# Last-layer ending: per-slot gate for the two summed experts, mixed-row gating moved from GpSimd to VectorE, and PE accumulation and final-gain load reordered

A Trainium2 kernel in raw Bass, reviewed for correctness before it was run.

## The reference

~~~python
import jax
import jax.numpy as jnp
from jax import lax
import numpy as np
D_MODEL = 1024
BATCH = 1
SEQ = 128
DEPTH = 2
DEC_BATCH = 1
DEC_SEQ = 256
PAST_LEN = 128
GRID_W = 64
N_HEADS_NA = 8
HEAD_DIM_NA = 64
WIN_H = 8
WIN_W = 16
N_HEADS_MLA = 8
QK_NOPE_DIM = 64
QK_ROPE_DIM = 32
V_HEAD_DIM = 64
Q_LORA_RANK = 256
KV_LORA_RANK = 128
D_NA = N_HEADS_NA * HEAD_DIM_NA
D_MLA = N_HEADS_MLA * V_HEAD_DIM
D_MIX = D_NA + D_MLA
PROJ_SPLITS = (D_NA, 2 * D_NA, 3 * D_NA, 3 * D_NA + Q_LORA_RANK, 3 * D_NA + Q_LORA_RANK + KV_LORA_RANK)
D_IN_PROJ = 3 * D_NA + Q_LORA_RANK + KV_LORA_RANK + QK_ROPE_DIM
N_EXPERTS = 16
N_EXPERT_GROUPS = 4
EXPERTS_PER_GROUP = N_EXPERTS // N_EXPERT_GROUPS
GROUP_SCORE_K = 2
TOP_K = 2
D_EXPERT = 512
ROPE_THETA = 10000.0
RMS_EPS = 1e-6
Q_BLOCK = 128
NA_SCALE = HEAD_DIM_NA ** -0.5
MLA_SCALE = (QK_NOPE_DIM + QK_ROPE_DIM) ** -0.5
kernel_name = 'natten_mla_grouped_moe_prefix_dit'
def _rms_norm(x, g):
    xf = x.astype(jnp.float32)
    y = xf * lax.rsqrt(jnp.mean(xf * xf, axis=-1, keepdims=True) + RMS_EPS)
    return (y * g.astype(jnp.float32)).astype(x.dtype)
def _modulation(cond, w_ada, b_ada):
    return jnp.split(jax.nn.silu(cond) @ w_ada + b_ada, 6, axis=-1)
def _modulate(x, g, shift, scale):
    return _rms_norm(x, g) * (1 + scale) + shift
def _axial_rope(x, rows, cols):
    half = QK_ROPE_DIM // 2
    freqs = 1.0 / (ROPE_THETA ** (jnp.arange(0, half, 2, dtype=jnp.float32) / half))
    def rot(xa, pos):
        ang = pos.astype(jnp.float32)[:, None] * freqs
        cos = jnp.cos(ang)[None, :, None, :]
        sin = jnp.sin(ang)[None, :, None, :]
        x1, x2 = jnp.split(xa.astype(jnp.float32), 2, axis=-1)
        return jnp.concatenate([x1 * cos - x2 * sin, x2 * cos + x1 * sin], axis=-1).astype(xa.dtype)
    return jnp.concatenate([rot(x[..., :half], rows), rot(x[..., half:], cols)], axis=-1)
def _block_attention(q, k, v, scale):
    b, lq, h, dk = q.shape
    qb = jnp.moveaxis(q.reshape(b, lq // Q_BLOCK, Q_BLOCK, h, dk), 1, 0)
    def one(qblk):
        s = jnp.einsum('bqhd,bkhd->bhqk', qblk, k).astype(jnp.float32) * scale
        p = jax.nn.softmax(s, axis=-1).astype(v.dtype)
        return jnp.einsum('bhqk,bkhd->bqhd', p, v)
    o = lax.map(one, qb)
    return jnp.moveaxis(o, 0, 1).reshape(b, lq, h, v.shape[-1])
def _neighbourhood_attention(q, k, v, k_ctx, v_ctx, rpb):
    b, s, h, d = q.shape
    rows = s // GRID_W
    kh = min(WIN_H, rows)
    ncb = GRID_W // WIN_W
    band = 2 * WIN_W
    qg = q.reshape(b, rows, ncb, WIN_W, h, d)
    kg = k.reshape(b, rows, GRID_W, h, d)
    vg = v.reshape(b, rows, GRID_W, h, d)
    col_start = jnp.clip(jnp.arange(ncb) * WIN_W - WIN_W // 2, 0, GRID_W - band)
    col_idx = col_start[:, None] + jnp.arange(band)
    q_col = jnp.arange(GRID_W).reshape(ncb, WIN_W)
    win_start = jnp.clip(q_col - WIN_W // 2, 0, GRID_W - WIN_W)
    key_col = col_idx[:, None, :]
    col_mask = (key_col >= win_start[..., None]) & (key_col < win_start[..., None] + WIN_W)
    col_off = jnp.clip(key_col - q_col[..., None] + WIN_W - 1, 0, 2 * WIN_W - 2)
    n_win = kh * band
    def one_row(r):
        rs = jnp.clip(r - kh // 2, 0, rows - kh)
        k_band = lax.dynamic_slice_in_dim(kg, rs, kh, axis=1)[:, :, col_idx]
        v_band = lax.dynamic_slice_in_dim(vg, rs, kh, axis=1)[:, :, col_idx]
        qr = lax.dynamic_index_in_dim(qg, r, axis=1, keepdims=False)
        row_off = rs + jnp.arange(kh) - r + WIN_H - 1
        bias = rpb[:, row_off[None, None, :, None], col_off[:, :, None, :]]
        s_win = jnp.einsum('bnqhd,bknwhd->bhnqkw', qr, k_band).astype(jnp.float32) * NA_SCALE + bias.astype(jnp.float32)
        s_win = jnp.where(col_mask[:, :, None, :], s_win, -jnp.inf)
        s_ctx = jnp.einsum('bnqhd,bchd->bhnqc', qr, k_ctx).astype(jnp.float32) * NA_SCALE
        p = jax.nn.softmax(jnp.concatenate([s_win.reshape(b, h, ncb, WIN_W, n_win), s_ctx], axis=-1), axis=-1).astype(v.dtype)
        p_win = p[..., :n_win].reshape(b, h, ncb, WIN_W, kh, band)
        return (jnp.einsum('bhnqkw,bknwhd->bnqhd', p_win, v_band)
                + jnp.einsum('bhnqc,bchd->bnqhd', p[..., n_win:], v_ctx))
    o = lax.map(one_row, jnp.arange(rows))
    return jnp.moveaxis(o, 0, 1).reshape(b, s, h, d)
def _project(h, w_in, q_norm_g, w_uq, kv_norm_g):
    b, l, _ = h.shape
    q_na, k_na, v_na, cq, ckv, k_rope = jnp.split(h @ w_in, PROJ_SPLITS, axis=-1)
    heads = lambda t: t.reshape(b, l, N_HEADS_NA, HEAD_DIM_NA)
    q_mla = (_rms_norm(cq, q_norm_g) @ w_uq).reshape(b, l, N_HEADS_MLA, QK_NOPE_DIM + QK_ROPE_DIM)
    return heads(q_na), heads(k_na), heads(v_na), q_mla, _rms_norm(ckv, kv_norm_g), k_rope
def _mla_kv(ckv, k_rope, w_ukv):
    b, l, _ = ckv.shape
    kv = (ckv @ w_ukv).reshape(b, l, N_HEADS_MLA, QK_NOPE_DIM + V_HEAD_DIM)
    k_r = jnp.broadcast_to(k_rope[:, :, None, :], (b, l, N_HEADS_MLA, QK_ROPE_DIM))
    return jnp.concatenate([kv[..., :QK_NOPE_DIM], k_r], axis=-1), kv[..., QK_NOPE_DIM:]
def _grouped_moe(h, w_router, b_router, w_gate, w_up, w_down):
    shape = h.shape
    t = h.reshape(-1, shape[-1])
    n = t.shape[0]
    aff = jax.nn.sigmoid((t @ w_router).astype(jnp.float32))
    sel = (aff + b_router.astype(jnp.float32)).reshape(n, N_EXPERT_GROUPS, EXPERTS_PER_GROUP)
    group_score = lax.top_k(sel, GROUP_SCORE_K)[0].sum(-1)
    g_idx = jnp.argmax(group_score, axis=-1)
    in_group = jnp.take_along_axis(sel, g_idx[:, None, None], axis=1)[:, 0]
    _, local = lax.top_k(in_group, TOP_K)
    e_idx = g_idx[:, None] * EXPERTS_PER_GROUP + local
    w_sel = jnp.take_along_axis(aff, e_idx, axis=1)
    w_sel = w_sel / jnp.sum(w_sel, axis=-1, keepdims=True)
    gates = jnp.sum(jax.nn.one_hot(e_idx, N_EXPERTS, dtype=jnp.float32) * w_sel[..., None], axis=1)
    hid = jax.nn.silu(jnp.einsum('nd,edf->nef', t, w_gate)) * jnp.einsum('nd,edf->nef', t, w_up)
    out = jnp.einsum('nef,efd->nd', hid * gates[..., None].astype(hid.dtype), w_down)
    return out.reshape(shape)
def _context_layer(x, mod, lw):
    n1, n2, w_in, qn, w_uq, kvn, w_ukv, w_out, w_router, b_router, w_gate, w_up, w_down = lw
    sh1, sc1, g1, sh2, sc2, g2 = mod
    b, l, _ = x.shape
    q_na, k_na, v_na, q_mla, ckv, k_rope = _project(_modulate(x, n1, sh1, sc1), w_in, qn, w_uq, kvn)
    o_na = _block_attention(q_na, k_na, v_na, NA_SCALE)
    k_mla, v_mla = _mla_kv(ckv, k_rope, w_ukv)
    o_mla = _block_attention(q_mla, k_mla, v_mla, MLA_SCALE)
    o = jnp.concatenate([o_na.reshape(b, l, D_NA), o_mla.reshape(b, l, D_MLA)], axis=-1) @ w_out
    x = x + g1 * o
    x = x + g2 * _grouped_moe(_modulate(x, n2, sh2, sc2), w_router, b_router, w_gate, w_up, w_down)
    return x, (k_na, v_na, ckv, k_rope)
def _latent_layer(x, mod, lw, rpb, ctx, rows_pos, cols_pos):
    n1, n2, w_in, qn, w_uq, kvn, w_ukv, w_out, w_router, b_router, w_gate, w_up, w_down = lw
    sh1, sc1, g1, sh2, sc2, g2 = mod
    k_ctx_na, v_ctx_na, ckv_ctx, krope_ctx = ctx
    b, s, _ = x.shape
    q_na, k_na, v_na, q_mla, ckv, k_rope = _project(_modulate(x, n1, sh1, sc1), w_in, qn, w_uq, kvn)
    o_na = _neighbourhood_attention(q_na, k_na, v_na, k_ctx_na, v_ctx_na, rpb)
    q_mla = jnp.concatenate([q_mla[..., :QK_NOPE_DIM],
                             _axial_rope(q_mla[..., QK_NOPE_DIM:], rows_pos, cols_pos)], axis=-1)
    k_rope = _axial_rope(k_rope[:, :, None, :], rows_pos, cols_pos)[:, :, 0, :]
    k_lat, v_lat = _mla_kv(ckv, k_rope, w_ukv)
    k_c, v_c = _mla_kv(ckv_ctx, krope_ctx, w_ukv)
    o_mla = _block_attention(q_mla, jnp.concatenate([k_c, k_lat], axis=1),
                             jnp.concatenate([v_c, v_lat], axis=1), MLA_SCALE)
    o = jnp.concatenate([o_na.reshape(b, s, D_NA), o_mla.reshape(b, s, D_MLA)], axis=-1) @ w_out
    x = x + g1 * o
    x = x + g2 * _grouped_moe(_modulate(x, n2, sh2, sc2), w_router, b_router, w_gate, w_up, w_down)
    return x
def setup_inputs(seed: int = 0) -> dict:
    key = jax.random.key(seed)
    ks = jax.random.split(key, 25)
    nrm = lambda k, shape, scale: jax.random.normal(k, shape, jnp.float32) * scale
    gain = lambda k, shape: 1.0 + 0.05 * jax.random.normal(k, shape, jnp.float32)
    return {
        'x_prompt': nrm(ks[0], (BATCH, SEQ, D_MODEL), 1.0),
        'x_sample': nrm(ks[1], (DEC_BATCH, DEC_SEQ, D_MODEL), 1.0),
        'cache_nat_k': nrm(ks[2], (DEC_BATCH, DEPTH, PAST_LEN, N_HEADS_NA, HEAD_DIM_NA), 1.0),
        'cache_nat_v': nrm(ks[3], (DEC_BATCH, DEPTH, PAST_LEN, N_HEADS_NA, HEAD_DIM_NA), 1.0),
        'cache_mla_ckv': nrm(ks[4], (DEC_BATCH, DEPTH, PAST_LEN, KV_LORA_RANK), 1.0),
        'cache_mla_krope': nrm(ks[5], (DEC_BATCH, DEPTH, PAST_LEN, QK_ROPE_DIM), 1.0),
        'c': nrm(ks[6], (DEC_BATCH, D_MODEL), 1.0),
        'c_ctx': nrm(ks[7], (D_MODEL,), 1.0),
        'norm1_g': gain(ks[8], (DEPTH, D_MODEL)),
        'norm2_g': gain(ks[9], (DEPTH, D_MODEL)),
        'w_ada': nrm(ks[10], (DEPTH, D_MODEL, 6 * D_MODEL), 0.2 * D_MODEL ** -0.5),
        'b_ada': nrm(ks[11], (DEPTH, 6 * D_MODEL), 0.01),
        'w_in': nrm(ks[12], (DEPTH, D_MODEL, D_IN_PROJ), D_MODEL ** -0.5),
        'q_norm_g': gain(ks[13], (DEPTH, Q_LORA_RANK)),
        'w_uq': nrm(ks[14], (DEPTH, Q_LORA_RANK, N_HEADS_MLA * (QK_NOPE_DIM + QK_ROPE_DIM)), Q_LORA_RANK ** -0.5),
        'kv_norm_g': gain(ks[15], (DEPTH, KV_LORA_RANK)),
        'w_ukv': nrm(ks[16], (DEPTH, KV_LORA_RANK, N_HEADS_MLA * (QK_NOPE_DIM + V_HEAD_DIM)), KV_LORA_RANK ** -0.5),
        'rpb': nrm(ks[17], (DEPTH, N_HEADS_NA, 2 * WIN_H - 1, 2 * WIN_W - 1), 0.02),
        'w_out': nrm(ks[18], (DEPTH, D_MIX, D_MODEL), D_MIX ** -0.5),
        'w_router': nrm(ks[19], (D_MODEL, N_EXPERTS), D_MODEL ** -0.5),
        'b_router': nrm(ks[20], (N_EXPERTS,), 0.01),
        'w_gate': nrm(ks[21], (DEPTH, N_EXPERTS, D_MODEL, D_EXPERT), D_MODEL ** -0.5),
        'w_up': nrm(ks[22], (DEPTH, N_EXPERTS, D_MODEL, D_EXPERT), D_MODEL ** -0.5),
        'w_down': nrm(ks[23], (DEPTH, N_EXPERTS, D_EXPERT, D_MODEL), D_EXPERT ** -0.5),
        'final_norm_g': gain(ks[24], (D_MODEL,)),
    }
def reference(x_prompt, x_sample, cache_nat_k, cache_nat_v, cache_mla_ckv, cache_mla_krope, c, c_ctx,
              norm1_g, norm2_g, w_ada, b_ada, w_in, q_norm_g, w_uq, kv_norm_g, w_ukv, rpb, w_out,
              w_router, b_router, w_gate, w_up, w_down, final_norm_g):
    s = x_sample.shape[1]
    t = jnp.arange(s)
    rows_pos = t // GRID_W
    cols_pos = t % GRID_W
    xc = x_prompt
    xs = x_sample
    nat_k, nat_v, mla_ckv, mla_krope = [], [], [], []
    for l in range(DEPTH):
        lw = (norm1_g[l], norm2_g[l], w_in[l], q_norm_g[l], w_uq[l], kv_norm_g[l], w_ukv[l], w_out[l],
              w_router, b_router, w_gate[l], w_up[l], w_down[l])
        mod_ctx = _modulation(c_ctx, w_ada[l], b_ada[l])
        mod_lat = [m[:, None, :] for m in _modulation(c, w_ada[l], b_ada[l])]
        xc, (k_na, v_na, ckv, k_rope) = _context_layer(xc, mod_ctx, lw)
        nat_k.append(k_na)
        nat_v.append(v_na)
        mla_ckv.append(ckv)
        mla_krope.append(k_rope)
        ctx = (cache_nat_k[:, l], cache_nat_v[:, l], cache_mla_ckv[:, l], cache_mla_krope[:, l])
        xs = _latent_layer(xs, mod_lat, lw, rpb[l], ctx, rows_pos, cols_pos)
    y_prompt = _rms_norm(xc, final_norm_g)
    y_sample = _rms_norm(xs, final_norm_g)
    new_nat_k = jnp.stack(nat_k, axis=1)
    new_nat_v = jnp.stack(nat_v, axis=1)
    new_mla_ckv = jnp.stack(mla_ckv, axis=1)
    new_mla_krope = jnp.stack(mla_krope, axis=1)
    return (y_prompt, y_sample, new_nat_k, new_nat_v, new_mla_ckv, new_mla_krope)
_drawn_inputs = setup_inputs
def setup_inputs(seed=0):
    import zlib
    import numpy as np
    out = dict(_drawn_inputs(seed))
    spreads = {}
    factors = {'cache_nat_k': 4.157,
     'cache_nat_v': 3.503,
     'cache_mla_ckv': 6.019,
     'cache_mla_krope': 8.0,
     'norm2_g': 2.846,
     'b_ada': 3.522,
     'q_norm_g': 8.0,
     'w_uq': 2.919,
     'rpb': 171.599,
     'b_router': 2.803}
    for name, (base, spread) in spreads.items():
        noise = np.random.default_rng([zlib.crc32(name.encode()), seed]).standard_normal(out[name].shape)
        drawn = base * np.exp(spread * noise) if base else spread * noise
        out[name] = jnp.asarray(drawn.astype(out[name].dtype))
    for name, factor in factors.items():
        out[name] = (out[name] * factor).astype(out[name].dtype)
    return out
~~~

## The kernel before

This version passed the check below.

Parts that the change does not touch are left out, as marked.

~~~python
import numpy as np
import concourse.bass as bass
from concourse import mybir
from contextlib import ExitStack
P = 128
D = 1024
KD = D // P
CTX, LAT = 128, 256
TOK = CTX + LAT
NT = TOK // P
DEPTH = 2
HEADS, HD = 8, 64
ROPE = 32
QKD = HD + ROPE
RANK_Q, RANK_KV = 256, 128
D_NA = HEADS * HD
REST = RANK_Q + RANK_KV + ROPE
PAST = 128
GRID = 64
WIN_H, WIN_W = 8, 16
RPB_ROWS, RPB_COLS = 2 * WIN_H - 1, 2 * WIN_W - 1
E_ALL, GROUPS, E_GROUP = 16, 4, 4
F = 512
CAP, MAIN, TAIL = 96, 64, 32
SPARE = (2, 6)
FIXED = 3
BIG = 4
SORTED = E_ALL - FIXED
UNITS_E = E_ALL + sum(SPARE)
AHEAD = E_ALL
END_PLACES = (8, 9, 10, 11)
GATE_ROW_PLACE, GAIN_ROW_PLACE = 13, 14
END_BANK = (0, 4, 2)
SUM_BANK = (0, 1, 3, 4, 5, 6, 0, 1)
SUMMED = 2
LAST = (E_ALL - 2, E_ALL - 1)
RANK_AT = (5, 7, 9, 11, 3, 4, 6, 8, 10, 12, 13) + LAST
SMALL = 2048
NSMALL = 19
SPLIT = (14, 15, 17, 18)
ROUND = (12, 0, 1, 2, 3, 8, 9, 10, 11, 13, 14, 15, 16, 17, 4, 5, 6, 7, 18)
SPARE_GU, SPARE_D = ((6, 7), (8, 9)), (10, 11)
BASE_SMALL = 8
EPS = 1e-6
NA_SCALE = HD ** -0.5
MLA_SCALE = QKD ** -0.5
SEGS = ((0, CTX, 0), (CTX, TOK, 1))
ADA_EARLY = 4
IT_REST, IT_V, IT_QK, IT_KOUT, IT_KC, IT_CQT, IT_CKVT, IT_KRT = 0, 3, 6, 14, 15, 16, 18, 19
IT_QM, IT_VM, IT_KM, IT_QMT, ITEMS = 20, 26, 30, 38, 46
UNITS = 24
OUT_DMAS = 4
COND_COLS = 32
MOD_AT = 128
LOGIT_AT = 384
ADA_PIECES = 12
ADA_ROUNDS = 3
POOL_LAT = (3, 6)
POOL_XN = (7,)
C_ID, C_TRI, C_ONE, C_MASK, C_COS, C_SIN, C_FOLD, C_SUM, C_SLOT, C_E, C_SUM_LAT, C_J, C_STEP, C_IOTA, C_TOKEN, C_PLACE, C_AT, C_TIE, C_RANK, C_N = (
# ... lines 61 to 65 left out
class Steps:
    def __init__(self, eng, sem):
        self.eng, self.sem, self.n = eng, sem, 0
    def did(self, ins):
        ins.then_inc(self.sem, 1)
        self.n += 1
    def sync(self):
        self.eng.wait_ge(self.sem, self.n)
class Loads:
# ... lines 75 to 87 left out
    def at(self, key):
        return self.table[key]
    def last(self, l, place):
        return self.tenants[l, place]
def expert_order():
# ... lines 93 to 134 left out
def build(nc, a, outs, scratch, h_rows, y_rows):
    f32, i32 = mybir.dt.float32, mybir.dt.int32
    ALU, ACT, AX = mybir.AluOpType, mybir.ActivationFunctionType, mybir.AxisListType
    with ExitStack() as ctx:
        arena = ctx.enter_context(nc.sbuf_tensor("arena", [P, 53104], f32))
# ... lines 140 to 190 left out
        hidT = tiles(latent_flat[:, 6144:6528], 4)
        y_sb = [latent_flat[:, 6528 + 1024 * i:7552 + 1024 * i] for i in range(2)]
        xg = [hT_flat[:, 1024 * i:1024 * i + 1024] for i in range(2)]
        htok = [y_sb[0], y_sb[1], xg[0]]
        y_spare_sb = ring[:, 4 * SMALL:4 * SMALL + 1024]
        x_spare = latent_in[:, 0:1024]
        first_hot = tiles(latent_flat[:, 4998:5286], NT)
        second_hot = tiles(latent_flat[:, 5376:5664], NT)
        last_hot = tiles(latent_flat[:, 7552:7936], NT)
        last_low = tiles(latent_flat[:, 7936:8128], NT)
        last_sel = k_out[:, 0:TOK]
        gate_row = [wide[:, D * s:D * s + D] for s in range(2)]
        gain_row = wide[:, 2 * D:3 * D]
        end_hi = tiles(extra[:, 0:NT * D], NT)
        end_lo = tiles(extra[:, 2 * SMALL:2 * SMALL + NT * D], NT)
        y_plain = xg[0][0:MAIN, :]
        y_hi, y_lo = end_hi, end_lo
        spot_hot = tiles(latent_flat[:, 3840:4416], 2 * NT)
        unit_val = latent_flat[:, 4416:4704].rearrange("p (j w u) -> p j w u", j=2 * NT, w=2)
        above = tiles(latent_flat[:, 4704:4854], 2 * NT)
        unit_hot = tiles(latent_flat[:, 4854:4998], 2 * NT)
        consts = take(C_N)
        ident = consts[:, C_ID:C_ID + P]
        tri = consts[:, C_TRI:C_TRI + P]
        ones = consts[:, C_ONE:C_ONE + P]
        mask = consts[:, C_MASK:C_MASK + GRID]
        cos = tiles(consts[:, C_COS:C_COS + 64], 2)
        sin = tiles(consts[:, C_SIN:C_SIN + 64], 2)
        e_idx = consts[:, C_E:C_E + E_ALL]
        rank_at = consts[:, C_AT:C_AT + SORTED]
        tie = consts[:, C_TIE:C_TIE + SORTED]
# ... lines 222 to 227 left out
        fold = consts[:, C_FOLD:C_FOLD + 8].rearrange("p (g s) -> p g s", g=4)
        sum_ctx, sum_lat = consts[:, C_SUM:C_SUM + E_ALL], consts[:, C_SUM_LAT:C_SUM_LAT + E_ALL]
        w_r = tiles(take(KD * COND_COLS), KD)
        b_r = take(E_ALL)
        rows = k_out[:, 0:3 * P]
        vec = tiles(take(3 * 66), 3)
        cond_wide = tiles(take(KD * COND_COLS), KD)
        kvg = tiles(take(2 * P), 2)
        rstd = take(P)
        mod = take(96).rearrange("p (c k s) -> p c k s", c=6, k=KD)
        gain = take(32).rearrange("p (n k s) -> p n k s", n=2, k=KD)
        eps = take(1)
        stat = take(6)
        rstat = vec[:, 2, 58:64]
        neg_max = take(4)
        sums = take(8)
        rsum = take(4)
        last_w = rstat[:, 0:NT]
        rope_t = ada_rows[:, 0:256]
        part_logits = ada_rows[:, 0:TOK]
        w_rg = ada_rows[:, 0:KD * COND_COLS].rearrange("p (k s e) -> p k s e", k=KD, s=2)
        rstd_sb = tiles(k_out[:, 0:TOK], NT)
        eps_wide = vec[:, 2, 64:65]
        warm = vec[:, 2, 65:66]
        pad = bias_flat[:, 0:RPB_ROWS * GRID]
        rt = tiles(take(10 * 48), 10)
        work = take(2 * sum(SPARE) * E_ALL)
        cmp = work[:, 0:4 * 48]
        rsum_rows = tiles(work[:, 0:2 * P], 2)
        group_hot = tiles(take(12), NT)
        shift_w, shift_row = rt[:, 8, 0:2 * E_ALL], rt[:, 9, :]
# ... lines 259 to 269 left out
        ctl = ctx.enter_context(nc.sbuf_tensor("ctl", [P, 2 + sum(SPARE)], i32))
        order = ctx.enter_context(nc.sbuf_tensor("order", [P, SORTED], i32))
        row_i = ctx.enter_context(nc.sbuf_tensor("row_i", [P, 2 * UNITS_E], i32))
        psum = ctx.enter_context(nc.psum_tensor("psum", [P, 8, 512], f32))
        bank = [psum[:, b, :] for b in range(8)]
        def sem(name):
            return ctx.enter_context(nc.semaphore(name))
# ... lines 277 to 399 left out
        def y_taken(eng, q):
            l, u = divmod(q, UNITS_E)
            if not is_spare(u):
                n = (E_ALL - SUMMED) // 2 * l + u // 2
                if n:
                    eng.wait_ge(y_out[0 if u in LAST else u % 2], 16 * n)
                return
            if u > AHEAD:
# ... lines 408 to 428 left out
        def overflow(eng, owned, body):
# ... lines 430 to 437 left out
            with eng.Else():
                pass_over(eng, [(s, at, share * sum(SPARE) // SPARE[0]) for s, at, share in owned(0)])
        def overflow_last(eng, body, again):
            used = eng.value_load(ctl[0:1, 0:1], min_val=0, max_val=1)
            with eng.If(used > 0):
# ... lines 443 to 446 left out
                again()
        def end_token(t):
            return 0 if t == 0 else 1
        @block.sync
        def _(sp):
# ... lines 452 to 454 left out
            def load(key, dst, src):
                _, need, _ = loads.at(key)
                if need:
                    sp.wait_ge(slot_free, need)
                sp.dma_start(dst, src).then_inc(landed_at(key)[0], 16)
            def load_rows(key, src):
                _, need, _ = loads.at(key)
                if need:
                    sp.wait_ge(slot_free, need)
                dsts = parts(key)
                n = key_rows(key) // len(dsts)
# ... lines 466 to 483 left out
            for l in range(DEPTH):
# ... lines 485 to 518 left out
                def spare_loads(o):
                    for u in spares(o):
                        k = sp.value_load(ctl[0:1, 2 + u - AHEAD:3 + u - AHEAD], min_val=0, max_val=E_ALL - 1)
                        gate_up_weights(l, u, k)
                        down_weights(l, u, k)
                    sp.wait_ge(slot_free, freed_before(l, spares(o)[-1] + 1))
                    sp.wait_ge(y_spare[l], 16 * sum(SPARE[0:o + 1]))
                if l == DEPTH - 1:
# ... lines 527 to 529 left out
                for i in range(2):
                    sp.wait_ge(y_out[i], 16 * (E_ALL - SUMMED) // 2 * (l + 1))
                sp.wait_ge(slot_free, max(loads.last(l, p) for p in END_PLACES) + 1)
                for t in range(NT):
                    sp.dma_start(y_hi[:, t, :], y_rows.ap()[P * t:P * t + P, :]).then_inc(y_hi_in[t], 16)
                    sp.dma_start(y_lo[:, t, :], y_rows.ap()[TOK + P * t:TOK + P * t + P, :]).then_inc(y_lo_in[t], 16)
                if l + 1 < DEPTH:
                    for j in range(ADA_EARLY):
                        ada_weights(l + 1, j)
            def end_loads(again):
                for t in range(NT):
                    sp.dma_start(end_hi[:, t, :], y_rows.ap()[P * t:P * t + P, :]).then_inc(y_hi_in[t], 16)
                    sp.dma_start(end_lo[:, t, :], y_rows.ap()[TOK + P * t:TOK + P * t + P, :]).then_inc(y_lo_in[t], 16)
            def end_stores(again):
                for t in range(NT):
                    sp.wait_ge(y_ready, NT * again + t + 1)
                    dst = outs[0][0, :, :] if t == 0 else outs[1][0, P * (t - 1):P * t, :]
                    sp.dma_start(dst, end_lo[:, t, :]).then_inc(stored_y, 16)
            def spares_first(o):
                if o == 0:
                    sp.wait_ge(stored_y, 16 * NT)
                spare_loads(o)
            def end_again():
                end_loads(1)
                end_stores(1)
                sp.wait_ge(stored_y, 32 * NT)
            sp.wait_ge(slot_free, loads.last(DEPTH - 1, GAIN_ROW_PLACE) + 1)
            sp.dma_start(gain_row, a["final_norm_g"].partition_broadcast(P)).then_inc(gain_in, 16)
            for i in range(2):
                sp.wait_ge(y_out[i], 16 * (E_ALL - SUMMED) // 2 * DEPTH)
            sp.wait_ge(slot_free, max(loads.last(DEPTH - 1, p) for p in END_PLACES) + 1)
            end_loads(0)
            end_stores(0)
            sp.wait_ge(routed, DEPTH)
            overflow_last(sp, spares_first, end_again)
            sp.wait_ge(out_free, DEPTH + 1)
            sp.wait_ge(stored_y, 16 * NT)
        @block.gpsimd
        def _(pool):
            pool.sem_inc(out_free, 1)
            pool.memset(rows[:, :], 0.0).then_inc(kr_zero, 1)
            pool.wait_ge(kr_zero, 1)
            at = rows[:, 2 * P:3 * P]
            pool.dma_start(at[0:8, :], a["c_ctx"].rearrange("(r c) -> r c", c=P)).then_inc(rows_in, 16)
            pool.dma_start(at[8:16, :], a["c"][0, :].rearrange("(r c) -> r c", c=P)).then_inc(rows_in, 16)
            pool.dma_start(at[16:24, :], a["final_norm_g"].rearrange("(r c) -> r c", c=P)).then_inc(rows_in, 16)
            for l in range(DEPTH):
                at = rows[:, P * l:P * l + P]
# ... lines 578 to 589 left out
            pool.dma_start(w_r[:, :, 0:E_ALL], a["w_router"].rearrange("(k p) e -> p k e", p=P)).then_inc(router_in, 16)
            pool.dma_start(b_r, a["b_router"].partition_broadcast(P)).then_inc(router_in, 16)
            for l in range(DEPTH):
                pool.dma_start(kvg[:, l, :], a["kv_norm_g"][l, :].partition_broadcast(P)).then_inc(router_in, 16)
            pool.wait_ge(pad_in, 16)
            pool.dma_start(scratch.ap(), pad[0:16, :]).then_inc(rpb_stored, 16)
# ... lines 596 to 633 left out
            for l in range(DEPTH):
# ... lines 635 to 643 left out
                def gather(u):
# ... lines 645 to 656 left out
                    pool.indirect_dma_start(x_of(u)[0:slots_of(u), :], None, h_rows.ap(),
                                            bass.IndirectOffsetOnAxis(ap=row_i[0:slots_of(u), u:u + 1], axis=0),
                                            bounds_check=TOK - 1, oob_is_err=False).then_inc(landed, 16)
                def scatter(u):
                    q = unit_of(l, u)
# ... lines 662 to 668 left out
                    pool.indirect_dma_start(y_rows.ap(), bass.IndirectOffsetOnAxis(ap=row_i[0:slots_of(u), UNITS_E + u:UNITS_E + u + 1], axis=0),
                                            y_of(q)[0:slots_of(u), :], None,
                                            bounds_check=2 * TOK - 1, oob_is_err=False).then_inc(taken, 16)
                modulate(2 * l + 1)
                pool.wait_ge(y_filled, 32)
                pool.wait_ge(second_ready, l + 1)
                pool.wait_ge(h_stored, 16 * NT * (l + 1))
                gather(1)
                pool.wait_ge(rows_ready, l + 1)
                for i in range(-1, E_ALL - SUMMED + 1):
                    if i + 3 < E_ALL:
                        gather(i + 3)
                    if i >= 1:
                        scatter(i - 1)
                def spare_rows(o):
                    units = spares(o)
                    for i in range(-2, len(units)):
                        if i + 2 < len(units):
                            gather(units[i + 2])
                        if i >= 0:
                            scatter(units[i])
                    pool.wait_ge(y_spare[l], 16 * sum(SPARE[0:o + 1]))
                def end_gates(again):
                    for t in range(NT):
                        pool.wait_ge(y_mixed, 2 * NT * l + NT * again + t + 1)
                        pool.wait_ge(row_ready, 4)
                        pool.tensor_tensor(end_hi[:, t, :], end_hi[:, t, :], gate_row[end_token(t)], ALU.mult).then_inc(mix_gated, 1)
                if l + 1 < DEPTH:
                    pool.wait_ge(routed, l + 1)
                    overflow(pool, lambda o: [], spare_rows)
                    modulate(2 * l + 2)
                    caches(l + 1)
                    biases(l + 1)
                else:
                    end_gates(0)
                    pool.wait_ge(routed, l + 1)
                    overflow_last(pool, spare_rows, lambda: end_gates(1))
        def copy_out(eng, l, parity, lo, hi, dst, width=512, parts=P, scale=None, start=lambda i: 0):
            for j in range(lo, hi):
                if j % 2 != parity:
                    continue
                i = j - lo
                eng.wait_ge(item_ps, ITEMS * l + j + 1)
                w = width(i) if callable(width) else width
                out = dst(i)
                src = bank[j % 4][start(i):start(i) + parts, 0:w]
                if len(out.shape) == 3:
                    src = src.rearrange("p (a b) -> p a b", a=out.shape[1])
                if parity == 0:
                    if scale is None:
                        ins = nc.scalar.activation(out, src, ACT.Copy)
                    else:
# ... lines 721 to 752 left out
        def _(pe):
# ... lines 754 to 795 left out
            def ada_piece(l, j):
# ... lines 797 to 806 left out
                if i < 3:
                    ins.then_inc(slot_free, 1)
                else:
                    ins.then_inc(ada_ps, 1)
                    pe.wait_ge(ada_ps, ADA_ROUNDS * l + r + 1)
                    pe.sem_inc(slot_free, 1)
            def ada_fold(l, r):
# ... lines 814 to 818 left out
                ins.then_inc(fold_ps, 1)
            def slots_T(q, frees=False):
                rows_landed(pe, q)
                if q:
# ... lines 823 to 826 left out
                for k in range(KD):
                    ins = nc.tensor.transpose(bank[4 + k // 4][:, CAP * (k % 4):CAP * (k % 4) + n], x[:, k, :], ident[0:n, 0:n])
                    if frees and k == 0:
                        ins.then_inc(slot_free, 1)
                ins.then_inc(xt_ps, 1)
            def first_rows(l):
# ... lines 833 to 857 left out
            def last_rows(l):
# ... lines 859 to 861 left out
                ins.then_inc(last_ps, 1)
            def gate_up(l, u, frees=False, between=None):
                q = unit_of(l, u)
                b = 2 * (q % 2)
# ... lines 866 to 870 left out
                def main(half):
                    for k in range(4 * half, 4 * half + 4):
                        ins = nc.tensor.matmul(bank[b][0:MAIN, :], hg[:, k, 0:MAIN], row(wg[half], k), start=(k == 0), stop=(k == KD - 1))
                        if frees and k == 0:
                            ins.then_inc(slot_free, 1)
                        ins = nc.tensor.matmul(bank[b][MAIN:P, :], hg[:, k, 0:MAIN], row(wu[half], k), start=(k == 0), stop=(k == KD - 1))
                    return ins
# ... lines 878 to 892 left out
                if tails:
                    ins = tail(0)
                ins.then_inc(slot_free, 1)
                if between:
                    between()
# ... lines 898 to 902 left out
            def hidden_T(q, frees):
# ... lines 904 to 908 left out
                for c in range(4):
                    ins = nc.tensor.transpose(out[:, c, 0:MAIN], gated[q % 2][64:128, c:F:4], ident[64:128, 64:128])
                    if frees and c == 0:
                        ins.then_inc(slot_free, 1)
                for c in range(2 if slots_of(q % UNITS_E) == CAP else 0):
                    ins = nc.tensor.transpose(out[:, c:4:2, MAIN:CAP], gated[q % 2][64:128, F + c:F + 2 * P:2], ident[64:128, 64:128])
                ins.then_inc(ht_ps, 1)
            def down(l, u):
# ... lines 917 to 934 left out
                if tails:
                    ins = tail(0)
                ins.then_inc(slot_free, 1)
                loaded(("d", l, u, 1))
                if tails:
                    tail(1)
                main(1).then_inc(down_ps, 1)
            def gate_rows():
                pe.wait_ge(diag_ready, 2)
                pe.wait_ge(hid_ready, unit_of(DEPTH - 1, LAST[0]) + 1)
                for n in range(4):
                    s, half = divmod(n, 2)
                    if n == 3:
                        pe.wait_ge(row_ready, 1)
                    nc.tensor.matmul(bank[(0, 1, 7, 0)[n]], ones, gate_row[s][:, 512 * half:512 * half + 512],
                                     start=True, stop=True).then_inc(row_ps, 1)
            def x_tokens(t):
                for k in range(KD):
                    out = bank[END_BANK[t] + k // 4][:, P * (k % 4):P * (k % 4) + P]
                    nc.tensor.matmul(out, xT[:, k, P * t:P * t + P], ident, start=(k % 4 == 0), stop=False, is_transpose=True)
            def x_early():
                pe.wait_ge(row_ready, 4)
                x_tokens(0)
                x_tokens(1)
            def end_products(again):
                if again:
                    for t in range(NT):
                        x_tokens(t)
                for t in range(NT):
                    s, b = end_token(t), END_BANK[t]
                    pe.wait_ge(mix_gated, NT * again + t + 1)
                    for half in range(2):
                        c = slice(512 * half, 512 * half + 512)
                        nc.tensor.matmul(bank[b + half], ident, end_hi[:, t, c], start=False, stop=False)
                    pe.wait_ge(pair_gated, s + 1)
                    for half in range(2):
                        c = slice(512 * half, 512 * half + 512)
                        ins = nc.tensor.matmul(bank[b + half], last_sel[:, P * t:P * t + P], y_sb[s][:, c], start=False, stop=True)
                    ins.then_inc(acc_ps, 1)
            used = {}
            def experts(l, units, steady=True, ends=False):
                def settle(u):
                    pe.wait_ge(down_ps, unit_of(l, u) + 1)
                    pe.sem_inc(slot_free, 1)
                if units[0]:
                    slots_T(unit_of(l, units[0]))
                else:
                    first_rows(l)
                for i, u in enumerate(units):
                    gate_up(l, u, frees=steady and i >= 2, between=x_early if ends and u == LAST[1] else None)
                    if u == 0:
                        last_rows(l)
                    if u == 1:
                        pe.wait_ge(last_ready, l + 1)
                    if i:
                        hidden_T(unit_of(l, units[i - 1]), frees=True)
# ... lines 991 to 1010 left out
            def combine(l):
                last = unit_of(l, LAST[1])
                pe.wait_ge(y_act, last + 1)
                pe.wait_ge(y_dve, last + 1)
                def pair(k):
                    nc.tensor.matmul(bank[SUM_BANK[k]][:, 0:TOK], y_sb[0][:, P * k:P * k + P], last_sel, start=True, stop=False)
                for k in range(6):
                    pair(k)
                for k in range(KD):
                    if k % 4 == 0:
                        pe.wait_ge(y_mixed, 2 * NT * l + NT * (k // 4 + 1))
                    if k >= 6:
                        pe.wait_ge(scat_done, 8 * l + k - 5)
# ... lines 1024 to 1043 left out
            def layer(l):
# ... lines 1045 to 1131 left out
                for m in range(4):
                    item_free(pe, l, IT_VM + m)
                    nc.tensor.matmul(bank[(IT_VM + m) % 4][:, :].rearrange("p (h d) -> p h d", h=HEADS), ckvT[:, P * m:P * m + P],
                                     wkv[:, :, 1, :], start=True, stop=True).then_inc(item_ps, 1)
                for pair in range(HEADS // 2):
                    two = (2 * pair, 2 * pair + 1)
                    for h in two:
                        item_free(pe, l, IT_KM + h)
                    for h in two:
                        nc.tensor.matmul(bank[(IT_KM + h) % 4][HD * (h % 2):HD * (h % 2) + HD, :], wkv[:, h, 0, :], ckvT[:, :],
                                         start=True, stop=True).then_inc(item_ps, 1)
                release(l, IT_QMT)
                pe.wait_ge(q_roped, l + 1)
# ... lines 1145 to 1213 left out
                for half in range(2):
                    loaded(("out", l, half))
                    w = tiles(slot(("out", l, half)), KD)
                    for m in range(4):
# ... lines 1218 to 1226 left out
                        if c == 0:
                            pe.wait_ge(shift_ready, l + 1)
                            nc.tensor.matmul(bank[1][:, 0:2 * E_ALL], ones, shift_w, start=True, stop=True).then_inc(shift_ps, 1)
                        if c >= 1:
                            norm_sum(2 * l + 1, c - 1)
# ... lines 1232 to 1268 left out
                nc.tensor.matmul(bank[5][:, 96:112], ones, hot[:, 0:16], start=False, stop=True)
                nc.tensor.matmul(bank[5][:, 112:160], ones, hot, start=True, stop=True).then_inc(rank_ps, 1)
                tokens(2)
                second_list(l)
# ... lines 1273 to 1297 left out
        def _(act):
# ... lines 1299 to 1363 left out
            def y_copy(q):
# ... lines 1365 to 1370 left out
                ins.then_inc(y_act, 1)
            def experts(l, units, ends=False):
                copy_slots(unit_of(l, units[0]))
                for i, u in enumerate(units):
                    gate_tanh(unit_of(l, u))
                    if u == 0:
                        act.wait_ge(last_ps, l + 1)
                        act.wait_ge(out_free, l + 2)
                        nc.scalar.activation(last_sel, bank[7][:, 0:TOK], ACT.Copy).then_inc(last_ready, 1)
                    if i:
                        hidden_copy(unit_of(l, units[i - 1]))
# ... lines 1382 to 1385 left out
                    if ends and u == LAST[0]:
                        for n in range(4):
                            s, half = divmod(n, 2)
                            act.wait_ge(row_ps, n + 1)
                            nc.scalar.activation(gate_row[s][:, 512 * half:512 * half + 512], bank[(0, 1, 7, 0)[n]], ACT.Copy).then_inc(row_ready, 1)
                hidden_copy(unit_of(l, units[-1]))
                if ends:
                    act.sem_inc(y_act, 1)
                else:
                    y_copy(unit_of(l, units[-1]))
            def end_scales(again):
                l = DEPTH - 1
                for t in range(NT):
                    act.wait_ge(y_hi_in[t], 16 * DEPTH + 16 * again)
                    nc.scalar.activation(end_hi[:, t, :], end_hi[:, t, :], ACT.Copy, scale=w_tok[:, t:t + 1]).then_inc(y_scaled, 1)
                load_table(ACT.Sqrt)
                for t in range(NT):
                    act.wait_ge(acc_ps, NT * again + t + 1)
                    st.did(nc.scalar.activation(end_hi[:, t, :], two_banks(END_BANK[t]), ACT.Square, accum_out=stat[:, t:t + 1]))
                    st.sync()
# ... lines 1406 to 1489 left out
        def _(dve):
# ... lines 1491 to 1502 left out
            v.tensor_copy(slot_base, consts[:, C_SLOT:C_SLOT + E_ALL]).then_inc(cum_zero, 1)
            v.memset(cap_e, float(MAIN)).then_inc(cum_zero, 1)
            for i in range(2):
                v.memset(cum[i][:, 0:8], 0.0).then_inc(cum_zero, 1)
# ... lines 1507 to 1545 left out
            def router_weights(l):
# ... lines 1547 to 1552 left out
                st.sync()
                v.tensor_reduce(shift_w, prod.rearrange("p (k x) -> p x k", k=KD), AX.X, ALU.add).then_inc(shift_ready, 1)
            def shift_rows(l):
                dve.wait_ge(shift_ps, l + 1)
# ... lines 1557 to 1586 left out
            def route(l):
# ... lines 1588 to 1704 left out
                do(v.tensor_tensor(last_hot[:, :, MAIN:P], *weighted(0, 1), ALU.mult))
                v.tensor_tensor(last_hot[:, :, MAIN:P], last_hot[:, :, MAIN:P], last_low, ALU.add).then_inc(last_hot_ready, 1)
                dve.wait_ge(last_hot_ready, l + 1)
            def spare_units(l):
# ... lines 1709 to 1740 left out
                dve.wait_ge(silu_ready, q + 1)
                if q >= 2:
                    dve.wait_ge(ht_ps, q - 1)
                v.scalar_tensor_tensor(gated[q % 2][64:128, 0:n], silu[:, 0:n], 0.5, g2[64:128, 0:n], ALU.mult, ALU.mult).then_inc(hid_ready, 1)
            def y_copy(q):
                dve.wait_ge(down_ps, q + 1)
                y_taken(dve, q)
                y = y_of(q)
                ins = v.tensor_copy(y[0:MAIN, 512:1024], bank[6][MAIN:P, :])
                for j in range(2, 4 if slots_of(q % UNITS_E) == CAP else 2):
                    ins = v.tensor_copy(y[MAIN:CAP, 256 * j:256 * j + 256], bank[7][TAIL * j:TAIL * j + TAIL, 0:256])
                ins.then_inc(y_dve, 1)
            def experts(l, units, ends=False):
                copy_slots(unit_of(l, units[0]))
                for i, u in enumerate(units):
                    gate(unit_of(l, u))
                    if i + 1 < len(units):
                        copy_slots(unit_of(l, units[i + 1]))
                    if ends and u == LAST[0]:
                        gate_diagonals()
                    if u == 0:
                        spare_units(l)
                    if i:
                        y_copy(unit_of(l, units[i - 1]))
                if not ends:
                    y_copy(unit_of(l, units[-1]))
            def gate_diagonals():
                dve.wait_ge(slot_free, loads.last(DEPTH - 1, GATE_ROW_PLACE) + 1)
                each = [P, KD, P]
                for s in range(2):
                    v.tensor_tensor(tiles(gate_row[s], KD), ident.unsqueeze(1).to_broadcast(each), mod[:, 5, :, s].unsqueeze(2).to_broadcast(each),
                                    ALU.mult).then_inc(diag_ready, 1)
            def end_mix(again, t):
                dve.wait_ge(y_lo_in[t], 16 * DEPTH + 16 * again)
                dve.wait_ge(y_scaled, 2 * NT * (DEPTH - 1) + NT * again + t + 1)
                v.scalar_tensor_tensor(end_hi[:, t, :], end_lo[:, t, :], w_tok[:, NT + t:NT + t + 1], end_hi[:, t, :], ALU.mult,
                                       ALU.add).then_inc(y_mixed, 1)
            def gate_first(s):
                v.tensor_tensor(y_sb[s][0:MAIN, :], y_plain, gate_row[s][0:MAIN, :], ALU.mult)
            def gate_second(s):
                for j in range(2):
                    c, r = slice(512 * j, 512 * j + 512), slice(MAIN * j, MAIN * j + MAIN)
                    ins = v.tensor_tensor(y_sb[s][MAIN:P, c], bank[6][r, :], gate_row[s][r, c], ALU.mult)
                ins.then_inc(pair_gated, 1)
                return ins
            def end_norm(again):
                dve.wait_ge(gain_in, 16)
                for t in range(NT):
                    r = rsum[:, t:t + 1]
                    dve.wait_ge(end_std, NT * again + t + 1)
                    st.did(v.reciprocal(r, stat[:, 3 + t:4 + t]))
                    st.sync()
                    v.scalar_tensor_tensor(end_lo[:, t, :], two_banks(END_BANK[t]), r, gain_row, ALU.mult, ALU.mult).then_inc(y_ready, 1)
            def ending():
                last = unit_of(DEPTH - 1, LAST[1])
                end_mix(0, 0)
                dve.wait_ge(y_act, last)
                dve.wait_ge(y_dve, last)
                dve.wait_ge(row_ready, 4)
                for i in range(2):
                    dve.wait_ge(y_out[i], 16 * (E_ALL - SUMMED) // 2 * DEPTH)
                gate_first(0)
                end_mix(0, 1)
                end_mix(0, 2)
                dve.wait_ge(down_ps, last + 1)
                gate_second(0)
                gate_first(1)
                gate_second(1)
                dve.wait_ge(pair_gated, 2)
                dve.sem_inc(y_dve, 1)
                end_norm(0)
            def combine(l):
                for k in range(KD):
                    dve.wait_ge(scat_ps, 8 * l + k + 1)
                    for lo, hi, s in SEGS:
                        ins = v.scalar_tensor_tensor(xT[:, k, lo:hi], bank[SUM_BANK[k]][:, lo:hi], mod[:, 5, k, s:s + 1], xT[:, k, lo:hi],
                                                     ALU.mult, ALU.add)
                    ins.then_inc(scat_done, 1)
            def modulation(l, c0, c1):
                n = (c1 - c0) * KD
                b = vec[:, l, KD * c0:KD * c1].unsqueeze(2).to_broadcast([P, n, 2])
                st.did(v.tensor_tensor(mod[:, c0:c1, :, :].rearrange("p c k s -> p (c k) s"),
                                       mod_in(l, c0 // 2)[:, MOD_AT + 2 * KD * c0:MOD_AT + 2 * KD * c1].rearrange("p (m s) -> p m s", s=2), b, ALU.add))
            def gains(l, i):
                g = vec[:, l, 48 + 8 * i:56 + 8 * i]
                st.sync()
                v.scalar_tensor_tensor(gain[:, i, :, :], mod[:, 1 + 3 * i, :, :], 1.0, g.unsqueeze(2).to_broadcast([P, KD, 2]),
                                       ALU.add, ALU.mult).then_inc(mod_ready, 1)
            dve.wait_ge(router_in, 64)
            for l in range(DEPTH):
# ... lines 1831 to 1872 left out
                def maxes(u):
# ... lines 1874 to 1877 left out
                    if kind == 0 and t > 0:
# ... lines 1879 to 1881 left out
                        dve.wait_ge(bias_added, 8 * l + 2 * pair + t)
                    v.tensor_reduce(neg_max[:, c:c + 2], s2[:, :, 0:n], AX.X, ALU.max, negate=True).then_inc(max_ready, 1)
                def reciprocals(u):
                    c, cs = 2 * (u % 2), 2 * (u % 4)
# ... lines 1886 to 1939 left out
                for half in range(2):
                    c = slice(512 * half, 512 * half + 512)
                    for t in range(NT):
                        if half == 0:
                            dve.wait_ge(y_lo_in[t], 16 * (l + 1))
                        dve.wait_ge(y_scaled, 2 * NT * l + NT * half + t + 1)
                        v.scalar_tensor_tensor(y_hi[:, t, c], y_lo[:, t, c], w_tok[:, NT + t:NT + t + 1], y_hi[:, t, c], ALU.mult,
                                               ALU.add).then_inc(y_mixed, 1)
                combine(l)
                dve.wait_ge(scat_done, 8 * l + 8)
            ending()
            dve.wait_ge(routed, DEPTH)
            def spares_first(o):
                if o == 0:
                    dve.wait_ge(y_ready, NT)
                experts(DEPTH - 1, spares(o))
            def end_again():
                for t in range(NT):
                    end_mix(1, t)
                end_norm(1)
            overflow_last(dve, spares_first, end_again)
_INS = ["x_prompt", "x_sample", "cache_nat_k", "cache_nat_v", "cache_mla_ckv", "cache_mla_krope", "c", "c_ctx", "norm1_g",
        "norm2_g", "w_ada", "b_ada", "w_in", "q_norm_g", "w_uq", "kv_norm_g", "w_ukv", "rpb", "w_out", "w_router",
        "b_router", "w_gate", "w_up", "w_down", "final_norm_g"]
_OUTS = [(1, CTX, D), (1, LAT, D), (1, DEPTH, CTX, HEADS, HD), (1, DEPTH, CTX, HEADS, HD), (1, DEPTH, CTX, RANK_KV),
         (1, DEPTH, CTX, ROPE)]
def _constants():
    c = np.zeros((P, C_N), np.float32)
    c[:, C_ID:C_ID + P] = np.eye(P)
    c[:, C_TRI:C_TRI + P] = np.triu(np.ones((P, P)), 1)
    c[:, C_ONE:C_ONE + P] = 1.0
    q = np.arange(P) % GRID
    lo = np.clip(q - WIN_W // 2, 0, GRID - WIN_W)
    key = np.arange(GRID)
    inside = (key[None] >= lo[:, None]) & (key[None] < lo[:, None] + WIN_W)
# ... lines 1975 to 2002 left out
def kernel(**inputs):
# ... lines 2004 to 2009 left out
    args = {n: nc.dram_tensor("in_" + n, arrays["in_" + n].shape, f32, kind="ExternalInput").ap() for n in _INS + ["consts"]}
    outs = [nc.dram_tensor(f"out_{i}", shape, f32, kind="ExternalOutput").ap() for i, shape in enumerate(_OUTS)]
    scratch = nc.dram_tensor("bias_padded", (DEPTH * HEADS, RPB_ROWS * GRID), f32, kind="Internal")
    h_rows = nc.dram_tensor("token_rows", (TOK, D), f32, kind="Internal")
    y_rows = nc.dram_tensor("expert_rows", (2 * TOK, D), f32, kind="Internal")
# ... lines 2015 to 2018 left out
~~~

## The change

The ending gated the last two experts' rows twice, once per conditioning segment, and kept both copies in `y_sb[0]` and `y_sb[1]`. Each slot holds only one token, so the change builds one gate row per slot, `from_ctx * (gate0 - gate1) + gate1`, while the last expert is still running, and gates the pair once. The gating of the mixed rows moves from GpSimd to VectorE, and TensorE accumulates the pair ahead of the mixed rows for tokens 1 and 2. The `final_norm_g` load now follows the loads of the expert rows.

~~~diff
--- before.py
+++ after.py
@@ -202,8 +202,9 @@
         gate_row = [wide[:, D * s:D * s + D] for s in range(2)]
         gain_row = wide[:, 2 * D:3 * D]
         end_hi = tiles(extra[:, 0:NT * D], NT)
         end_lo = tiles(extra[:, 2 * SMALL:2 * SMALL + NT * D], NT)
+        slot_gate, slot_gate_low = latent_in, caches_flat[0:MAIN, 0:512]
         y_plain = xg[0][0:MAIN, :]
         y_hi, y_lo = end_hi, end_lo
         spot_hot = tiles(latent_flat[:, 3840:4416], 2 * NT)
         unit_val = latent_flat[:, 4416:4704].rearrange("p (j w u) -> p j w u", j=2 * NT, w=2)
@@ -239,8 +240,9 @@
         eps = take(1)
         stat = take(6)
         rstat = vec[:, 2, 58:64]
         neg_max = take(4)
+        from_ctx, from_ctx_low = neg_max[:, 0:1], neg_max[0:MAIN, 1:2]
         sums = take(8)
         rsum = take(4)
         last_w = rstat[:, 0:NT]
         rope_t = ada_rows[:, 0:256]
@@ -552,14 +554,14 @@
             def end_again():
                 end_loads(1)
                 end_stores(1)
                 sp.wait_ge(stored_y, 32 * NT)
-            sp.wait_ge(slot_free, loads.last(DEPTH - 1, GAIN_ROW_PLACE) + 1)
-            sp.dma_start(gain_row, a["final_norm_g"].partition_broadcast(P)).then_inc(gain_in, 16)
             for i in range(2):
                 sp.wait_ge(y_out[i], 16 * (E_ALL - SUMMED) // 2 * DEPTH)
             sp.wait_ge(slot_free, max(loads.last(DEPTH - 1, p) for p in END_PLACES) + 1)
             end_loads(0)
+            sp.wait_ge(slot_free, loads.last(DEPTH - 1, GAIN_ROW_PLACE) + 1)
+            sp.dma_start(gain_row, a["final_norm_g"].partition_broadcast(P)).then_inc(gain_in, 16)
             end_stores(0)
             sp.wait_ge(routed, DEPTH)
             overflow_last(sp, spares_first, end_again)
             sp.wait_ge(out_free, DEPTH + 1)
@@ -687,23 +689,18 @@
                             gather(units[i + 2])
                         if i >= 0:
                             scatter(units[i])
                     pool.wait_ge(y_spare[l], 16 * sum(SPARE[0:o + 1]))
-                def end_gates(again):
-                    for t in range(NT):
-                        pool.wait_ge(y_mixed, 2 * NT * l + NT * again + t + 1)
-                        pool.wait_ge(row_ready, 4)
-                        pool.tensor_tensor(end_hi[:, t, :], end_hi[:, t, :], gate_row[end_token(t)], ALU.mult).then_inc(mix_gated, 1)
                 if l + 1 < DEPTH:
                     pool.wait_ge(routed, l + 1)
                     overflow(pool, lambda o: [], spare_rows)
                     modulate(2 * l + 2)
                     caches(l + 1)
                     biases(l + 1)
                 else:
-                    end_gates(0)
                     pool.wait_ge(routed, l + 1)
-                    overflow_last(pool, spare_rows, lambda: end_gates(1))
+                    pool.wait_ge(pair_gated, 1)
+                    overflow_last(pool, spare_rows, lambda: None)
         def copy_out(eng, l, parity, lo, hi, dst, width=512, parts=P, scale=None, start=lambda i: 0):
             for j in range(lo, hi):
                 if j % 2 != parity:
                     continue
@@ -959,19 +956,24 @@
             def end_products(again):
                 if again:
                     for t in range(NT):
                         x_tokens(t)
-                for t in range(NT):
-                    s, b = end_token(t), END_BANK[t]
+                def mixed(t, last):
                     pe.wait_ge(mix_gated, NT * again + t + 1)
                     for half in range(2):
-                        c = slice(512 * half, 512 * half + 512)
-                        nc.tensor.matmul(bank[b + half], ident, end_hi[:, t, c], start=False, stop=False)
-                    pe.wait_ge(pair_gated, s + 1)
+                        ins = nc.tensor.matmul(bank[END_BANK[t] + half], ident, end_hi[:, t, 512 * half:512 * half + 512], start=False, stop=last)
+                    return ins
+                def paired(t, last):
+                    pe.wait_ge(pair_gated, 1)
                     for half in range(2):
-                        c = slice(512 * half, 512 * half + 512)
-                        ins = nc.tensor.matmul(bank[b + half], last_sel[:, P * t:P * t + P], y_sb[s][:, c], start=False, stop=True)
-                    ins.then_inc(acc_ps, 1)
+                        ins = nc.tensor.matmul(bank[END_BANK[t] + half], last_sel[:, P * t:P * t + P], y_sb[0][:, 512 * half:512 * half + 512],
+                                               start=False, stop=last)
+                    return ins
+                mixed(0, False)
+                paired(0, True).then_inc(acc_ps, 1)
+                for t in range(1, NT):
+                    paired(t, False)
+                    mixed(t, True).then_inc(acc_ps, 1)
             used = {}
             def experts(l, units, steady=True, ends=False):
                 def settle(u):
                     pe.wait_ge(down_ps, unit_of(l, u) + 1)
@@ -1752,8 +1754,10 @@
                 ins.then_inc(y_dve, 1)
             def experts(l, units, ends=False):
                 copy_slots(unit_of(l, units[0]))
                 for i, u in enumerate(units):
+                    if ends and u == LAST[1]:
+                        slot_gates()
                     gate(unit_of(l, u))
                     if i + 1 < len(units):
                         copy_slots(unit_of(l, units[i + 1]))
                     if ends and u == LAST[0]:
@@ -1774,16 +1778,30 @@
                 dve.wait_ge(y_lo_in[t], 16 * DEPTH + 16 * again)
                 dve.wait_ge(y_scaled, 2 * NT * (DEPTH - 1) + NT * again + t + 1)
                 v.scalar_tensor_tensor(end_hi[:, t, :], end_lo[:, t, :], w_tok[:, NT + t:NT + t + 1], end_hi[:, t, :], ALU.mult,
                                        ALU.add).then_inc(y_mixed, 1)
-            def gate_first(s):
-                v.tensor_tensor(y_sb[s][0:MAIN, :], y_plain, gate_row[s][0:MAIN, :], ALU.mult)
-            def gate_second(s):
-                for j in range(2):
-                    c, r = slice(512 * j, 512 * j + 512), slice(MAIN * j, MAIN * j + MAIN)
-                    ins = v.tensor_tensor(y_sb[s][MAIN:P, c], bank[6][r, :], gate_row[s][r, c], ALU.mult)
-                ins.then_inc(pair_gated, 1)
-                return ins
+            def end_gate(again, t):
+                dve.wait_ge(row_ready, 4)
+                dve.wait_ge(y_mixed, 2 * NT * (DEPTH - 1) + NT * again + t + 1)
+                v.tensor_tensor(end_hi[:, t, :], end_hi[:, t, :], gate_row[end_token(t)], ALU.mult).then_inc(mix_gated, 1)
+            def slot_gates():
+                dve.wait_ge(row_ready, 4)
+                dve.wait_ge(last_ready, DEPTH)
+                dve.wait_ge(slot_free, loads.last(DEPTH - 1, 15) + 1)
+                st.did(v.tensor_reduce(from_ctx, last_sel[:, 0:CTX], AX.X, ALU.add))
+                st.sync()
+                st.did(v.tensor_scalar(from_ctx, from_ctx, 0.0, None, ALU.is_gt))
+                st.did(v.tensor_tensor(slot_gate, gate_row[0], gate_row[1], ALU.subtract))
+                st.sync()
+                st.did(v.tensor_copy(from_ctx_low, from_ctx[MAIN:P, :]))
+                st.sync()
+                st.did(v.scalar_tensor_tensor(slot_gate_low, slot_gate[0:MAIN, 0:512], from_ctx_low, gate_row[1][0:MAIN, 0:512], ALU.mult, ALU.add))
+                st.sync()
+                st.did(v.scalar_tensor_tensor(slot_gate, slot_gate, from_ctx, gate_row[1], ALU.mult, ALU.add))
+                st.sync()
+            def gate_pair():
+                v.tensor_tensor(y_sb[0][MAIN:P, 0:512], bank[6][0:MAIN, :], slot_gate_low, ALU.mult)
+                v.tensor_tensor(y_sb[0][MAIN:P, 512:1024], bank[6][MAIN:P, :], slot_gate[MAIN:P, 512:1024], ALU.mult).then_inc(pair_gated, 1)
             def end_norm(again):
                 dve.wait_ge(gain_in, 16)
                 for t in range(NT):
                     r = rsum[:, t:t + 1]
@@ -1793,22 +1811,21 @@
                     v.scalar_tensor_tensor(end_lo[:, t, :], two_banks(END_BANK[t]), r, gain_row, ALU.mult, ALU.mult).then_inc(y_ready, 1)
             def ending():
                 last = unit_of(DEPTH - 1, LAST[1])
                 end_mix(0, 0)
+                end_gate(0, 0)
                 dve.wait_ge(y_act, last)
                 dve.wait_ge(y_dve, last)
-                dve.wait_ge(row_ready, 4)
                 for i in range(2):
                     dve.wait_ge(y_out[i], 16 * (E_ALL - SUMMED) // 2 * DEPTH)
-                gate_first(0)
-                end_mix(0, 1)
-                end_mix(0, 2)
+                v.tensor_tensor(y_sb[0][0:MAIN, :], y_plain, slot_gate[0:MAIN, :], ALU.mult)
                 dve.wait_ge(down_ps, last + 1)
-                gate_second(0)
-                gate_first(1)
-                gate_second(1)
-                dve.wait_ge(pair_gated, 2)
+                gate_pair()
+                dve.wait_ge(pair_gated, 1)
                 dve.sem_inc(y_dve, 1)
+                for t in range(1, NT):
+                    end_mix(0, t)
+                    end_gate(0, t)
                 end_norm(0)
             def combine(l):
                 for k in range(KD):
                     dve.wait_ge(scat_ps, 8 * l + k + 1)
@@ -1955,8 +1972,9 @@
                 experts(DEPTH - 1, spares(o))
             def end_again():
                 for t in range(NT):
                     end_mix(1, t)
+                    end_gate(1, t)
                 end_norm(1)
             overflow_last(dve, spares_first, end_again)
 _INS = ["x_prompt", "x_sample", "cache_nat_k", "cache_nat_v", "cache_mla_ckv", "cache_mla_krope", "c", "c_ctx", "norm1_g",
         "norm2_g", "w_ada", "b_ada", "w_in", "q_norm_g", "w_uq", "kv_norm_g", "w_ukv", "rpb", "w_out", "w_router",
~~~

## The check

The check is the build for the chip, then a run in the instruction-level simulator with its race detector on. The run must end, and the outputs must be finite and agree with the reference within bounds. The ways it can end:

A. it passes
B. a data race: two accesses to the same memory (SBUF, PSUM or DRAM) that nothing orders, a PSUM bank conflict among them
C. a semaphore race: a wait that different increments can meet, or an increment or clear that is not ordered with a wait and can change what the wait sees
D. deadlock or hang: instructions wait on each other for ever, whether the build finds the cycle, the simulator stops, or the run times out
E. NaN or inf turns up in an output or on the way
F. wrong values: finite, but they differ from the reference by more than the check allows
G. a read of memory that was never written or still holds another tile's data, or an access out of bounds
H. the build refuses the kernel: no space, an operand or instruction that the hardware rules do not allow, or a check of the builder such as low-precision accumulation
I. the chip stops the program with an error

## The review, before the run

**Wait for memory before the last gate (deadlock risk).** `slot_gates()` runs on VectorE before `gate(unit 15)`. It waits for `row_ready` 4, `last_ready` DEPTH and `slot_free >= loads.last(DEPTH - 1, 15) + 1`.
- TensorE already waits for `row_ready` 4 in `x_early`, inside `gate_up(15)`. `gate(15)` needs that product anyway, so this wait adds no new edge. The inputs of `gate_rows` (`diag_ready` 2, `hid_ready` of unit 14) come from VectorE's trip 14, as does `y_copy(13)`.
- `last_ready` rises at `u == 0`, so it reaches 2 early.
- Place 15 stands two after place 13 in `ROUND`, and `gate_diagonals` already waits for place 13 one trip earlier. Assume six half-weights per expert (96 keys over 19 places), started at `ROUND[0]` and loaded in order of use. Then place 15 ends with the second down half of expert 13, which `gate_up(15)` frees at its first matmul. Even a tenant in `gate_up(15)` would be released without `gate(15)`. Only the second down half of expert 14 or the down weights of expert 15 would hang, and the place 13 wait makes that implausible.

**Scratch reuse.** `slot_gate` is `latent_in` and `slot_gate_low` is part of `caches_flat`.
- The single place 15 wait covers both only if they lie in place 15, or in one freed earlier. Place 15 is in `SPLIT`, so two separate pieces fit, but the layout is not shown.
- `x_spare` also lies in `latent_in`. GpSimd now waits for `pair_gated` 1 before any spare gather, and that increment follows every read of `slot_gate`.
- `slot_gate` is used whole against 1024-column `gate_row`, while `x_spare` slices `[:, 0:1024]`. If `latent_in` were wider, the build would reject the subtraction. This is the place that deserves the least trust.
- `neg_max` is idle after attention. ScalarE's reads of it precede `silu_ready`, which VectorE has waited on.

**RAW inside `slot_gates`.** Each dependent pair has `st.sync()` between. `slot_gate_low` is built from the difference before the in-place update overwrites `slot_gate`, with a sync between. It executes once, outside any runtime branch, so the Python count of `st` matches.

**Partitions.** `from_ctx_low` moves slots 64–127 to partitions 0–63 by a one-input copy. `bank[6][0:MAIN]` then meets `slot_gate_low` on partitions 0–63, and `bank[6][MAIN:P]` meets `slot_gate[MAIN:P, 512:1024]`. Two SBUF inputs always start in the same quadrant, and each instruction has only one PSUM input.

**Values.** `last_sel` holds positive normalised weights and exact zeros, so the sum over columns 0–127 is positive exactly for a context token. Empty slots take gate 1 and are multiplied by zero. Rounding in `(g0 - g1) + g1` is negligible.

**Counts.**
- `y_mixed` is 6 after layer 0. `end_gate` waits for 7, 8, 9 and then 10, 11, 12 on the second pass, each after its own `end_mix`.
- `mix_gated` rises once per token and pass, and TensorE waits for `NT * again + t + 1`.
- `pair_gated` rises once, and every shown wait asks for 1.
- `acc_ps` still rises once per token, in order 0, 1, 2.

**PSUM.** `x_tokens` starts each bank. Every later matmul uses `start=False`, so order within the group is free, and `stop` sits on the final one. TensorE writes banks 0–5 while VectorE reads bank 6. `Square` overwrites `end_hi[t]` only after `acc_ps`, which follows `mixed(t)` for every token.

**Ending and overflow.** `y_sb[0]` is overwritten only after the `y_out` waits, as before. `y_plain` is guarded by `y_act` and `y_dve`. `mixed(0)` needs only `end_gate(0, 0)`, which precedes the pair. The second pass reuses the intact `y_sb[0]`. The gain load targets place 14 under its own wait, and `end_norm` waits for `gain_in`.

**Chances.** A 75%, B 7%, C 1%, D 5%, E 1%, F 3%, G 1%, H 6%, I 1%.

Forecast: A.

## The result

The version passed the check. It also gave the right result on a Trainium2 chip.

## Which parts matter

Each of these was run through the same check:

- the change without its part at lines 562 to 695 (from `end_stores(0)`) of the kernel before: deadlocked ("DeadlockException: Deadlock detected! / simulate(): machine quiescent with 5 timeline(s) still parked — deadlock: /   core 0 I-1414: parked on SemWait { wait: SyncWait { sync_type: semaphore, id: 244, ant_name: Some("y_ready"), wait_mode: sem_ge_imm, wait_value: Some(1), wait_reg: None }, receive_overhead_ns: 0 }")

## Why

**Gain load.** This is the one place that a run decides. `end_norm` begins with `dve.wait_ge(gain_in, 16)`, and only then increments `y_ready`. `gain_in` is raised by the single `sp.dma_start(gain_row, ...)` shown, which the change moves from before `end_loads(0)` to between `end_loads(0)` and `end_stores(0)`.

The run without the part "at lines 562 to 695" drops the re-inserted load while the deletion at the old place stays. By the diff's line numbers the part also covers the removal of `def end_gates` on GpSimd. Its calls are deleted elsewhere, so a leftover definition would do nothing.

That run stopped with a timeline parked on `y_ready` with wait value 1. This matches the first trip of `end_stores(0)`, `sp.wait_ge(y_ready, NT * again + t + 1)` with both numbers 0. By the code, VectorE sits at `gain_in` in `end_norm(0)`, after its mixes and gates, and no load remains to release it. The message names only one of the five parked timelines, so VectorE's place is read from the code.

The position matters too. With the load after `end_stores(0)`, sync would wait for `y_ready` before issuing it, and VectorE would wait for `gain_in` before raising `y_ready`, which is a true cycle (not run).

**`slot_gates` before the last gate.** VectorE waits there for `row_ready` 4. ScalarE raises that in the trip of `LAST[0]`, from the products of `gate_rows`. Those need `diag_ready` 2 and `hid_ready` of unit 14, which VectorE supplies earlier, through `gate(unit_of(l, u))` and `gate_diagonals()` in the trip before. Both holders stand ahead of the waiter in VectorE's order. Calling `slot_gates` ahead of `gate_diagonals` would make VectorE wait for its own later work (not run).

**Scratch rows.** `latent_in` also backs `x_spare`. GpSimd's old `end_gates(0)` is gone, and `pool.wait_ge(pair_gated, 1)` now stands before `overflow_last`. `pair_gated` rises on the last instruction of `gate_pair`, which is the last read of `slot_gate` and stands after the `y_plain` product. Without it nothing in the lines shown keeps a spare gather from overwriting the gate rows while VectorE reads them; the gather's own waits are left out (not run).

**Dependent steps on VectorE.** Each result in `slot_gates` is followed by `st.sync()` before its use. `slot_gate_low` is built from the difference before the in-place update of `slot_gate`. `end_gate` waits for `y_mixed` at 7, 8 and 9 on the first pass, because layer 0 raises it six times.

**Counts.** `pair_gated` now rises once, and TensorE, VectorE and GpSimd all wait for 1. A wait left at the old value 2 would never be met (not run). ScalarE waits at `acc_ps` 1 after scaling all three tiles. TensorE reaches it from `mixed(0, False)` and `paired(0, True)`, whose own waits need only `end_gate(0, 0)` and the pair, both ahead of tokens 1 and 2 in `ending`.

**Values.** A slot carries one token, so one row per slot replaces two gated copies. `from_ctx` is 1 where the `last_sel` columns below `CTX` sum to a positive number. Empty slots meet zero weights in the product.

**Not settled.** The layout of `latent_in`, `caches_flat` and place 15 is in lines left out. No run shows whether the overflow branch was taken, so `end_again` may not have run, and the GpSimd wait, which runs either way, may have had no spare gather to hold back. No run removes a wait in `slot_gates`.

## On a chip

The result states that this version gave the right result on a Trainium2 chip, so for that run nothing of correctness is left open, though another run could still take the other side of `with eng.If(used > 0)`. The Trainium skill's VectorE page says that a same-engine read right after a write can be stale on silicon without a semaphore; the `st.sync()` calls, the `y_mixed` wait and, for `y_plain`, the `y_dve` wait cover the dependent pairs in the added code.

## The review in hindsight

The forecast was right. What decided it was tracing the new waits of `slot_gates` back to VectorE's own earlier trip ("as does `y_copy(13)`" and the inputs of `gate_rows`), together with the count that `pair_gated` rises once and every shown wait asks for 1.

One gap is real. The gain load got a single sentence: "The gain load targets place 14 under its own wait, and `end_norm` waits for `gain_in`." That checks the memory and the consumer, but not the load's position relative to `end_stores(0)`, which waits for the `y_ready` that `end_norm` raises. The run with that insertion missing deadlocked with a timeline parked at that wait. The order in the printed diff is correct, so nothing was misjudged.

The closing of the place 15 wait rested on an assumed number of keys per expert, as the review said; the lines that would settle it are left out, and the pass bears it out only indirectly.

## What to carry to other kernels

When a load is moved within one queue, check it against the waits on both sides: it must be issued before any wait on that queue that its consumer satisfies only after using the load. Here the removal and the insertion are one unit, and the removal without the insertion deadlocked with the reported wait on `y_ready`, one step downstream of the missing `gain_in`. When a parked wait is reported, go to the engine that raises that semaphore and look at what it waits for first.
